# A change to a kernel

A Trainium2 kernel in Tile. Each change is traced through the code before it is run; then its result is given, and at the end why.

## The inputs

From the reference program:

~~~python
D_MODEL = 2048
BATCH = 1
SEQ = 256
DEPTH = 2
N_MIXERS = 3
ROPE_THETA = 500000.0
ROPE_FRACTION = 4
Q_BLOCK = 128
NORM_EPS = 1e-6
ADA_CHUNKS = 6
FFN_HIDDEN = -(-8 * D_MODEL // (3 * 256)) * 256
DA_HEADS = D_MODEL // 128
DA_QK_DIM = 64
DA_V_DIM = 2 * DA_QK_DIM
DA_Q_COLS = DA_HEADS * 2 * DA_QK_DIM
DA_IN = 2 * DA_Q_COLS + DA_HEADS * DA_V_DIM
SSD_INNER = 2 * D_MODEL
SSD_HEAD_DIM = 64
SSD_HEADS = SSD_INNER // SSD_HEAD_DIM
SSD_GROUPS = 8
SSD_HPG = SSD_HEADS // SSD_GROUPS
SSD_STATE = 128
SSD_CONV = 4
SSD_CHUNK = 128
SSD_CONV_DIM = SSD_INNER + 2 * SSD_GROUPS * SSD_STATE
SSD_IN = SSD_INNER + SSD_CONV_DIM + SSD_HEADS
SA_HEADS = D_MODEL // 128
SA_KV_HEADS = 4
SA_HEAD_DIM = 128
SA_REP = SA_HEADS // SA_KV_HEADS
IDX_HEADS = 16
IDX_DIM = 64
TOPK_MAX = 256
SA_IN = SA_HEADS * SA_HEAD_DIM + 2 * SA_KV_HEADS * SA_HEAD_DIM + IDX_HEADS * IDX_DIM + IDX_DIM + IDX_HEADS
kernel_name = 'hybrid_diffattn_ssd_dsa_block'
~~~

The reference program's inputs, by name, type and shape:

~~~text
x: float32 [1, 256, 2048]
c: float32 [1, 2048]
positions: int32 [1, 256]
norm1_g: float32 [2, 2048]
norm2_g: float32 [2, 2048]
ada_w: float32 [2, 2048, 12288]
ada_b: float32 [2, 12288]
ffn_w_gate_up: float32 [2, 2048, 11264]
ffn_w_down: float32 [2, 5632, 2048]
da_w_in: float32 [1, 2048, 6144]
da_w_out: float32 [1, 2048, 2048]
da_q_norm_g: float32 [1, 64]
da_k_norm_g: float32 [1, 64]
da_lambda_q1: float32 [1, 64]
da_lambda_k1: float32 [1, 64]
da_lambda_q2: float32 [1, 64]
da_lambda_k2: float32 [1, 64]
da_subln_g: float32 [1, 128]
ssd_w_in: float32 [1, 2048, 10304]
ssd_conv_w: float32 [1, 4, 6144]
ssd_conv_b: float32 [1, 6144]
ssd_dt_bias: float32 [1, 64]
ssd_a_log: float32 [1, 64]
ssd_d_skip: float32 [1, 64]
ssd_norm_g: float32 [1, 4096]
ssd_w_out: float32 [1, 4096, 2048]
sa_w_in: float32 [0, 2048, 4176]
sa_w_out: float32 [0, 2048, 2048]
sa_q_norm_g: float32 [0, 128]
sa_k_norm_g: float32 [0, 128]
sa_idx_k_norm_g: float32 [0, 64]
~~~

## The kernel

This version passes the check below. Parts that the changes do not touch are left out, as marked.

~~~python
import math
from collections import deque
from contextlib import ExitStack
import concourse.bass as bass
import concourse.tile as tile
from concourse import mybir
from concourse.bass_isa import ReduceOp
from concourse.masks import make_identity
from concourse._compat import with_exitstack
F32 = mybir.dt.float32
F32R = mybir.dt.float32r
BF16 = mybir.dt.bfloat16
# ... lines 13 to 16 left out
PSUM = bass.MemoryType.PSUM
D = 2048
T = 256
F = 5632
EPS = 1e-6
NEG = -1.0e30
INV_FREQ = [1.0, 0.1939227432012558, 0.03760603070259094, 0.007292664609849453,
            0.0014142135623842478, 0.00027424818836152554, 5.3182957344688475e-05,
            1.0313385246263351e-05]
LAMBDA_INIT = 0.8 - 0.6 * math.exp(-0.3 * 0)
# ... lines 27 to 33 stand in the diff
    "da_w_in": [(c, 512) for c in range(0, 6144, 512)],
    "da_w_out": [(c, 512) for c in range(0, 2048, 512)],
    "ffn_w_gate_up": [(c, 512) for c in range(0, 11264, 512)],
    "ffn_w_down": [(c, 512) for c in range(0, 2048, 512)],
    "ssd_w_in": [(c, 512) for c in range(0, 8704, 512)] + [(8704, 384), (9088, 384), (9472, 384), (9856, 448)],
    "ssd_w_out": [(c, 512) for c in range(0, 2048, 512)],
}
GRANULES = [(0, 256), (256, 256), (512, 512), (1024, 512), (1536, 512)]
LAG = 2
class Laid:
    def __init__(self, ap, name, rows, layer=0):
        self.ap, self.pieces = ap, PIECES[name]
        self.at, n = {}, 0
        for col, w in self.pieces:
            self.at[col] = n, w
# ... lines 49 to 51 left out
    def unit(self, row, col, n):
        at, w = self.at[col]
        assert w == n and row % 256 == 0
        return bass.AP(tensor=self.ap.tensor, offset=self.ap.offset + self.base + row * self.width + 256 * at,
                       ap=[[2 * n, 128], [1, 2 * n]])
def lay(w, name):
    import numpy as np
    parts = []
    for m in w:
        blocks = [m[:, c:c + n].reshape(-1, 2, 128, n).transpose(0, 2, 1, 3).reshape(m.shape[0] // 256, -1)
                  for c, n in PIECES[name]]
        parts.append(np.concatenate(blocks, axis=1).reshape(-1))
    return np.ascontiguousarray(np.concatenate(parts)[None, :])
# ... lines 65 to 73 stand in the diff
    c1 = math.floor(r * 512.0) / 512.0
    r -= c1
    c2 = math.floor(r * 2.0 ** 21) / 2.0 ** 21
    r -= c2
    c3 = math.floor(r * 2.0 ** 33) / 2.0 ** 33
    return c1, c2, c3, r - c3
@with_exitstack
def block_kernel(ctx: ExitStack, tc: tile.TileContext, x, c, positions, norm1_g, norm2_g, ada_w, ada_b,
                 ada_m,
# ... lines 83 to 85 left out
    ffn_gu, ffn_dn, da_in, da_out, ssd_in, ssd_out = (
        [Laid(ap, name, rows, layer) for layer in range(2)]
        for ap, name, rows in ((ffn_gu, "ffn_w_gate_up", D), (ffn_dn, "ffn_w_down", F), (da_in, "da_w_in", D),
                               (da_out, "da_w_out", D), (ssd_in, "ssd_w_in", D), (ssd_out, "ssd_w_out", 2 * D)))
    pe, act, dve, pool, sp = nc.tensor, nc.scalar, nc.vector, nc.gpsimd, nc.sync
# ... lines 91 to 107 left out
    const = ctx.enter_context(tc.tile_pool(name="const", bufs=1))
    rawp = ctx.enter_context(tc.tile_pool(name="rawp", bufs=RAW_BUFS))
    wp = ctx.enter_context(tc.tile_pool(name="wp", bufs=W_BUFS))
    actp = ctx.enter_context(tc.tile_pool(name="actp", bufs=4))
    rowp = ctx.enter_context(tc.tile_pool(name="rowp", bufs=1))
    t2 = ctx.enter_context(tc.tile_pool(name="t2", bufs=4))
    sm = ctx.enter_context(tc.tile_pool(name="sm", bufs=16))
    psum = ctx.enter_context(tc.tile_pool(name="psum", bufs=4, space=PSUM))
    ctx.enter_context(tc.manual_schedule())
    def bank(tag):
        return psum.tile([128, 512], F32, tag=tag, name=tag, bufs={"mm": 4, "wk": 3, "po": 1}[tag])
    def tmp(name="tmp"):
# ... lines 120 to 125 stand in the diff
    lagging = []
    waiting = {"u": 0}
    limit = {"u": W_BUFS}
    jobs = deque()
    ripe = deque()
    ada = {"rate": 0.0, "acc": 0.0}
    free = {"wk": 3, "po": 1, "epi": EPI, "e0": 3, "e1": 1, "on": 1}
# ... lines 133 to 136 left out
    def give(what, n=1):
        free[what] += n
    active = []
    pending = deque()
    def start(gen):
        if next(gen, StopIteration) is not StopIteration:
            active.append(gen)
        return gen
    gap = {"n": 0}
    hurry = []
    def step_all():
        for g in list(active):
            if next(g, StopIteration) is StopIteration:
                active.remove(g)
        gap["n"] -= 1
        if pending and gap["n"] <= 0 and pending[0][0]():
            _, g, n = pending.popleft()
            gap["n"] = n
            if next(g, StopIteration) is not StopIteration:
                active.append(g)
    def room():
        if not ada.get("metered"):
            return True
        if max(load["dve"] + 1200.0 * len(ripe), load["dma"]) > load["pe"] + ada["metered"]:
# ... lines 161 to 163 left out
    def tick():
# ... lines 165 to 172 left out
        ada["acc"] = min(ada["acc"] + ada["rate"], 4.0)
        for k in ("dve", "dma"):
            load[k] = max(load[k], load["pe"] - 4000.0)
        while ada["acc"] >= 1.0 and jobs and room():
            jobs.popleft()()
            ada["acc"] -= 1.0
        if not jobs:
            ada["acc"] = 0.0
        step_all()
# ... lines 182 to 188 left out
    def flush_steps():
        while active or pending:
            step_all()
    def step_until(gen):
        while gen in active:
            step_all()
# ... lines 195 to 209 left out
    def call(fn):
        fifo.append(("c", fn))
    def split_unit(w, row, col, n, p=wp):
        raw = rawp.tile([128, 2, 512], F32, tag="raw", name="raw")
        load["dma"] += 1270.0
        sp.dma_start(raw.rearrange("p a n -> p (a n)")[:, :2 * n], w.unit(row, col, n))
        raw = raw.rearrange("p a n -> p (a n)")[:, :2 * n].rearrange("p (a n) -> p a n", n=n)
        wh = p.tile([128, 2, 512], F32R, tag="wh", name="wh", bufs=W_BUFS)
        wl = p.tile([128, 2, 512], F32R, tag="wl", name="wl", bufs=W_BUFS)
        act.copy(wh[:, :, :n], raw)
        low_parts()
        lagging.append(lambda: dve.tensor_tensor(wl[:, :, :n], raw, wh[:, :, :n].bitcast(F32),
# ... lines 222 to 226 left out
    def push_unit(w, row, col, n, mm):
# ... lines 228 to 231 left out
        fifo.append(("u", lambda: mm(u)))
    def load_raw(ap):
        raw = rawp.tile([128, 2, 512], F32, tag="raw", name="raw").rearrange("p a n -> p (a n)")
        sp.dma_start(raw, ap)
        return raw
    def push_raw(ap, fn):
        while len(stream) > 3:
            stream.popleft()[1]()
        raw = load_raw(ap)
        stream.append([LAG, lambda: fn(raw)])
    def products(ps, hl, half, w, n, first, last):
        h, l = hl
        wh, wl = w
        for a in range(2):
            k = 2 * half + a
            pe.matmul(ps[:, :n], h[:, k, :], wh[:, a, :n], start=first and a == 0, stop=False)
            pe.matmul(ps[:, :n], h[:, k, :], wl[:, a, :n], start=False, stop=False)
            pe.matmul(ps[:, :n], l[:, k, :], wh[:, a, :n], start=False, stop=last and a == 1)
    def feature_products(bk, hl, half, w, n, first, last):
        h, l = hl
        wh, wl = w
        for a in range(2):
            k = 2 * half + a
            for v, m in ((wh, h), (wh, l), (wl, h)):
                for f in range(n // 128):
                    o = (f % 2) * 256
                    pe.matmul(bk()[f // 2][:, o:o + 256], v[:, a, f * 128:(f + 1) * 128],
                              m[:, k, :], start=first and a == 0 and v is wh and m is h and f % 2 == 0,
                              stop=last and a == 1 and v is wl, skip_group_check=True)
    class Banks:
        def __init__(self, tags=("mm", "mm")):
            self.tags = tags
            self.b = None
        def __call__(self):
            if self.b is None:
                self.b = [bank(t) for t in self.tags]
            return self.b
    tail = []
    def push_features(bk, hq, w, row, col, n, first, last):
        def run(u, half):
            feature_products(bk, hq(), half, u, n, first and half == 0, last and half == 1)
        for half in range(2):
            push_unit(w, row + half * 256, col, n, lambda u, half=half: run(u, half))
    def push_k4(bk, hq, w, row, col, n, first, last, keep=False, between=None):
        def run(u, half):
            def block(b):
                products(bk()[b], hq()[b], half, u, n, first and half == 0, last and half == 1)
            if keep:
                tail.append(block)
                return 0
            for b in range(2):
                block(b)
                if hurry and b == 0:
                    step_all()
# ... lines 286 to 297 left out
    def split_act(parts):
        h, l = act_tiles()
        for at, src in parts:
            act.copy(at(h), src)
            dve.tensor_tensor(at(l), src, at(h).bitcast(F32), op=ALU.subtract)
        return blocks((h, l))
    ident = const.tile([128, 128], F32, name="ident")
    make_identity(nc, ident)
    class Columns:
        def __init__(self, groups, st, queue):
            self.groups = groups
            self.st = st
            for i, (_, aps) in enumerate(groups):
                r = 0
                for a in aps:
                    queue.dma_start(self.st[r:r + a.shape[0], i, :], a)
                    r += a.shape[0]
        def finish(self, i):
            t = self.groups[i][0]
            n = t.shape[1]
            ps = bank("wk")
            pe.transpose(ps[:, :n], self.st[:n, i, :], ident[:n, :n])
            dve.tensor_copy(t, ps[:, :n])
    gcols = const.tile([128, 65], F32, name="gcols")
    bias_cols = [const.tile([128, 64], F32, name=f"bias{l}") for l in range(2)]
    bias_rows = ada_b.rearrange("l (v k p) -> l v k p", v=6, p=128)
    crows = rowp.tile([16, 128], F32, tag="acc", name="crows", bufs=2)
    sp.dma_start(crows, c.rearrange("o (k p) -> (o k) p", p=128))
    cols0 = Columns([
                     (gcols, [norm1_g.rearrange("l (k p) -> (l k) p", p=128),
                              norm2_g.rearrange("l (k p) -> (l k) p", p=128), subln_g]),
                     (bias_cols[0], [bias_rows[0, v:v + 2].rearrange("v k p -> (v k) p") for v in (0, 3)]),
                     (bias_cols[1], [bias_rows[1, v:v + 2].rearrange("v k p -> (v k) p") for v in (0, 3)])],
                    actp.tile([128, 8, 128], F32, tag="ah", name="stage"), act)
    xt = [const.tile([128, D], F32, name=f"x_{b}") for b in range(2)]
    xq = [[xt[b][:, q * 512:(q + 1) * 512] for q in range(4)] for b in range(2)]
    ones = const.tile([128, 1], F32, name="ones")
# ... lines 335 to 342 stand in the diff
    subc = const.tile([128, 1], F32, name="subc")
    def rstd_of(ss, n, count, name, out=None):
        v = small(n, name) if out is None else out
        pool.tensor_scalar(v, ss, 1.0 / count, EPS, op0=ALU.mult, op1=ALU.add)
        pool.tensor_tensor(v, v, neghalf[:, :n], op=ALU.pow)
        return v
    ssq = [[const.tile([128, 4], F32, name=f"ssq_{l}_{b}") for b in range(2)] for l in range(2)]
# ... lines 350 to 353 left out
    def ada_job(layer, vec, finish, gate=False):
        st = {}
        last = 16 if gate else 15
        def unit(hf, k):
            def run():
                col = vec * D + hf * 1024
                raw = rawp.tile([128, 2, 512], F32, tag="raw", name="raw")
                rv = raw.rearrange("p a n -> p (a n)")
                load["dma"] += 1270.0
                if k == 16:
                    sp.dma_start(rv, bcast(ada_b[layer, col:col + 1024], 1024))
                else:
                    sp.dma_start(rv, ada_w[layer, k * 128:(k + 1) * 128, col:col + 1024])
                def use():
                    if k == 0:
                        st["acc"] = rowp.tile([128, 1024], F32, tag="acc", name="acc", bufs=2)
                        dve.tensor_scalar(st["acc"], rv, cT[:, 0:1], None, op0=ALU.mult)
                    else:
                        acc = st["acc"]
                        dve.scalar_tensor_tensor(acc, rv, 1.0 / 128.0 if k == 16 else cT[:, k:k + 1], acc,
                                                 op0=ALU.mult, op1=ALU.add)
                    if k == last:
                        acc = st["acc"]
                        ripe.append([1, lambda: finish(acc, hf)])
                ripe.append([RIPE, use])
            return run
        for hf in range(2):
            for k in range(last + 1):
                jobs.append(unit(hf, k))
    sums = tc.dram_tile([2, 8, 128], F32, name="sums")
    def to_cols(acc, finish, hf):
        def steps():
            if ada.get("by_pool"):
                row = rowp.tile([128, D], F32, tag="gate", name="row")
                for i in range(2):
                    o = slice(i * 512, i * 512 + 512)
                    pool.partition_all_reduce(row[:, o], acc[:, o], 128, ReduceOp.add)
                pool.dma_start(sums[hf].rearrange("k p -> (k p)")[None, :], row[0:1, 0:1024])
                t = tmp("sums")[:8, :128]
                pool.dma_start(t, sums[hf])
                for _ in range(10):
                    yield
                yield from take("wk")
                ps = bank("wk")
                pe.transpose(ps[:, :8], t, ident[:8, :8])
                yield
                finish(ps[:, :8])
                give("wk")
                return
            yield from take("wk")
            ps = bank("wk")
            for k in range(8):
                pe.matmul(ps[:, k:k + 1], acc[:, k * 128:(k + 1) * 128], ones, start=True, stop=True)
            yield
            finish(ps[:, :8])
            give("wk")
        active.append(steps())
    def fin_shift(key, bias):
        t = mods["T", key] = const.tile([128, 16], F32, name=f"sh{key}")
        def f(acc, hf):
            sl = slice(8 * hf, 8 * hf + 8)
            to_cols(acc, lambda ps: dve.tensor_tensor(t[:, sl], ps, bias[:, sl], op=ALU.add), hf)
        return f
    def fin_scale(key, bias, g):
        t = mods["S", key] = const.tile([128, 16], F32, name=f"sc{key}")
        def f(acc, hf):
            sl = slice(8 * hf, 8 * hf + 8)
            def finish(ps):
                dve.tensor_tensor(t[:, sl], ps, bias[:, sl], op=ALU.add)
                dve.scalar_tensor_tensor(t[:, sl], t[:, sl], 1.0, g[:, sl], op0=ALU.add, op1=ALU.mult)
            to_cols(acc, finish, hf)
        return f
    def fin_gate(key):
        def f(acc, hf):
            if hf == 0:
                mods["G", key] = rowp.tile([128, D], F32, tag="gate", name="gate")
# ... lines 430 to 434 left out
    class Norm:
# ... lines 436 to 439 left out
        def rstd(self, b):
            s = small(1, "ssum")
            dve.tensor_reduce(s, ssq[self.par][b], axis=AX.X, op=ALU.add)
            self.r[b] = rstd_of(s, 1, D, "rstd")
# ... lines 444 to 450 left out
        def transposes(self, b, q, xn, tag="wk"):
            ps = bank(tag)
# ... lines 453 to 455 left out
        def finish(self, b, q, on_act=False, later=False):
            ps = self.ps.pop((b, q))
            hm = tmp("hm")
            if q not in self.whole:
                self.whole[q] = act_tiles()
                self.h[q] = blocks(self.whole[q])
            h, l = self.h[q][b]
            hm3 = hm.rearrange("p (k t) -> p k t", k=4)
            for a in range(2):
                for i in (2 * a, 2 * a + 1):
                    k = 4 * q + i
                    o, p = hm3[:, i, :], ps[:, i * 128:(i + 1) * 128]
                    if on_act:
                        act.activation(o, p, AF.Identity, bias=self.Tm[:, k:k + 1], scale=self.S[:, k:k + 1])
                    else:
                        dve.tensor_scalar(o, p, self.S[:, k:k + 1], self.Tm[:, k:k + 1],
                                          op0=ALU.mult, op1=ALU.add)
            for a in range(2):
                k2 = slice(2 * a, 2 * a + 2)
                act.copy(h[:, k2, :], hm3[:, k2, :])
            def low():
                for a in range(2):
                    k2 = slice(2 * a, 2 * a + 2)
                    dve.tensor_tensor(l[:, k2, :], hm3[:, k2, :], h[:, k2, :].bitcast(F32), op=ALU.subtract)
            if later:
                return low
            low()
# ... lines 483 to 487 left out
        def push(self, w, col, n, bk, features=False, after=None):
            for q in range(4):
                self.push_q(q, w, col, n, bk, features)
                if after and q == 1:
                    call(after)
    def ahead_unit(end, i):
        w, col, n = end["next"]
        end.setdefault("xs", []).append(split_unit(w, i * 256, col, n, end["xp"]))
    def cross(end, norm, w, col, n, bk, leave):
        resid, xs = end["resid"], end["xs"]
        def first(b, q, halves=(0, 1)):
# ... lines 499 to 513 left out
        norm.finish(0, 0)
        low = norm.finish(0, 1, True, True)
# ... lines 516 to 524 left out
        first(0, 0)
        first(0, 1, (0,))
# ... lines 527 to 529 left out
        first(0, 1, (1,))
        norm.finish(1, 0)
        low = norm.finish(1, 1, True, True)
        low2 = norm.finish(0, 2, False, True)
# ... lines 534 to 538 left out
        first(1, 0)
        first(1, 1, (0,))
        norm.transposes(1, 2, xn2)
        first(1, 1, (1,))
        leave()
        norm.finish(1, 2, True)
# ... lines 545 to 547 left out
        norm.finish(0, 3)
        low_parts()
        norm.finish(1, 3, True)
    def residual(ps, b, ch, gate, par, final=False):
        t = tmp("res")
        dve.tensor_tensor(t, ps, gate[:, ch * 512:(ch + 1) * 512], op=ALU.mult)
        dve.tensor_tensor(xq[b][ch], xq[b][ch], t, op=ALU.add)
        if final:
            q = sp if ch == 3 else pool
# ... lines 557 to 559 left out
    def residuals(bk, ch, key, par, final=False, blocks=(0, 1)):
# ... lines 561 to 563 left out
    dc = ph.enter_context(tc.tile_pool(name="dc", bufs=1))
    op_ = ph.enter_context(tc.tile_pool(name="op", bufs=8))
    pha = ExitStack()
    dp = pha.enter_context(tc.tile_pool(name="dp", bufs=1))
    for b in range(2):
        sp.dma_start(xt[b], x[0, b * 128:(b + 1) * 128, :])
    wide = rowp.tile([128, D], F32, tag="gate", name="junk")
    rx = []
    def row_scale(b):
        s = small(1, "ssum")
        act.activation(wide, xt[b], AF.Square, accum_out=s)
        rx.append(rstd_of(s, 1, D, "rstd"))
    row_scale(0)
    ps = bank("wk")
# ... lines 578 to 584 stand in the diff
    pool.memset(c32m, 1.0 / 32.0)
    gate0 = mods["G", "m0"] = rowp.tile([128, D], F32, tag="gate", name="gate")
    posi = dc.tile([128, 2], I32, name="posi")
    pool.dma_start(posi, positions.rearrange("o (b t) -> t (o b)", t=128))
    gbs, gcol = {}, {}
    for nm, g in (("q", q_g), ("k", k_g)):
        gbs[nm] = dc.tile([128, 16], F32, name=f"gb{nm}")
        pool.dma_start(gbs[nm], bcast(g[0], 16))
# ... lines 593 to 599 stand in the diff
    def rotary_tables():
        posf = dc.tile([128, 2], F32, name="posf")
        dve.tensor_copy(posf, posi)
        ang = dc.tile([128, 2, 8], F32, name="ang")
        for i in range(8):
            dve.tensor_scalar(ang[:, :, i], posf, INV_FREQ[i], None, op0=ALU.mult)
        lm = tmp("lm")[:, :128].rearrange("p (i d) -> p i d", i=2)
        dve.tensor_tensor(lm, lv[:, 0:4:2, :], lv[:, 1:4:2, :], op=ALU.mult)
        dve.tensor_reduce(ls, lm, axis=AX.X, op=ALU.add)
        yield
        parts = two_pi_parts()
        trig = []
        for name, off in (("sin", 0.0), ("cos", 0.25)):
            t = dc.tile([128, 2, 8], F32, name=name)
            kk = dc.tile([128, 2, 8], F32, name=name + "k")
            kh = dc.tile([128, 2, 8], F32, name=name + "h")
# ... lines 616 to 623 left out
            for p in parts[:3]:
# ... lines 625 to 628 left out
            dve.scalar_tensor_tensor(t, kk, -parts[3], t, op0=ALU.mult, op1=ALU.add)
# ... lines 630 to 632 left out
            trig.append(t)
# ... lines 634 to 640 left out
        dve.tensor_scalar(nlam, nlam, -LAMBDA_INIT, None, op0=ALU.add)
        for nm, sc in (("q", 0.125), ("k", 1.0)):
            gb, gc = gbs[nm], gcol[nm]
            A = dc.tile([128, 2, 16], F32, name=f"A{nm}")
            Bt = dc.tile([128, 2, 16], F32, name=f"B{nm}")
            g1 = gb[:, None, 0:8].to_broadcast([128, 2, 8])
            g2 = gb[:, None, 8:16].to_broadcast([128, 2, 8])
            dve.tensor_tensor(A[:, :, 0:8], cos, g1, op=ALU.mult)
            dve.tensor_tensor(A[:, :, 8:16], cos, g2, op=ALU.mult)
# ... lines 650 to 652 left out
            tabs[nm] = (A, Bt)
# ... lines 654 to 659 left out
    nlam = dc.tile([128, 1], F32, name="nlam")
    negm = []
    for qb in range(2):
        m = dc.tile([128, 512], BF16, name=f"negm{qb}")
# ... lines 664 to 668 left out
        negm.append(m)
    identb = dc.tile([128, 128], BF16, name="identb")
    dve.tensor_copy(identb, ident)
    S0 = const.tile([128, 16], F32, name="S0")
    T0 = const.tile([128, 16], F32, name="T0")
    xT = [dp.tile([128, 4, 256], F32, tag=t, name=f"x{t}", bufs=2) for t in ("qT", "qT", "kT", "kT")]
    whole, hq = {}, {}
    def turn_x(q):
        for b in range(2):
            xn = tmp("xn")
            dve.tensor_scalar(xn, xq[b][q], rx[b], None, op0=ALU.mult)
            ps = bank("wk")
            for i in range(4):
                pe.transpose(ps[:, i * 128:(i + 1) * 128], xn[:, i * 128:(i + 1) * 128], ident)
            act.copy(xT[q][:, :, b * 128:(b + 1) * 128], ps.rearrange("p (k t) -> p k t", k=4))
    def modulate(gi):
        f, n = GRANULES[gi]
        for k in range(f // 128, (f + n) // 128, 2):
# ... lines 687 to 691 left out
            k2 = slice(2 * half, 2 * half + 2)
# ... lines 693 to 696 left out
            act.copy(h[:, k2, :], hm)
# ... lines 698 to 700 left out
    def item(vec, f, u):
        at = ((vec * 8 + f // 256) * 4 + u) * 131072
        return bass.AP(tensor=ada_m.tensor, offset=ada_m.offset + at, ap=[[1024, 128], [1, 1024]])
    def sums_of(vec, f, n, tag):
        st, items = {}, []
        def use(raw, sub, u):
            if sub == 0 and u == 0:
                st["ps"] = bank(tag)
            o = sub * 256
            for a in range(4):
                k = 4 * u + a
                pe.matmul(st["ps"][32 * a:32 * a + 32, o:o + 256], cT32[:, k, :], raw[:, a * 256:(a + 1) * 256],
                          start=(u == 0), stop=(u == 3), tile_position=(0, 32 * a), skip_group_check=True)
            if u == 3 and o + 256 == n:
                st["sb"] = tmp("adasb")
                act.copy(st["sb"][:, :n], st["ps"][:, :n])
        for sub in range(n // 256):
            for u in range(4):
                items.append((item(vec, f + 256 * sub, u), lambda raw, sub=sub, u=u: use(raw, sub, u)))
        return st, items
    def granule(gi):
        f, n = GRANULES[gi]
        sl = slice(f // 128, (f + n) // 128)
        nk = n // 128
        out_ = []
        for vec in range(2):
            st, items = sums_of(vec, f, n, ("po", "wk")[vec])
# ... lines 728 to 734 stand in the diff
                    dve.scalar_tensor_tensor(t[:, sl], t[:, sl], 1.0, n1c[0][:, sl], op0=ALU.add, op1=ALU.mult)
# ... lines 736 to 752 stand in the diff
    part = {}
    ready = {}
    def epilogue(nm, dst, n, src):
        A, Bt = tabs[nm]
        yield from take("epi")
        sqs = []
        for b in range(2):
            sq = tmp("sq")
            act.activation(sq, src[b], AF.Square)
            sqs.append(sq)
# ... lines 763 to 765 left out
        for b in range(2):
            ss = small(8, "qss")
            dve.tensor_reduce(ss, sqs[b].rearrange("p (g d) -> p g d", d=64), axis=AX.X, op=ALU.add)
            rs.append(rstd_of(ss, 8, 64, "qr", rq[hg][b] if nm == "q" else None))
# ... lines 770 to 777 left out
        for b in range(2):
            rt = dp.tile([128, 8, 16], F32, tag="rt", name="rt", bufs=2)
# ... lines 780 to 783 left out
            rts.append(rt)
        yield
        for b in range(2):
            dve.tensor_tensor(q3[b][:, :, 0:16], q3[b][:, :, 0:16],
                              A[:, b, None, :].to_broadcast([128, 8, 16]), op=ALU.mult)
            dve.tensor_tensor(q3[b][:, :, 0:16], q3[b][:, :, 0:16], rts[b], op=ALU.add)
        yield
        for b in range(2):
            yield from take("wk")
            ps = bank("wk")
# ... lines 794 to 801 left out
    def complete(n):
# ... lines 803 to 806 left out
        def steps():
            while hg >= 2 and begun[hg - 2] < 3:
                yield
            nm = "qk"[i]
            dst = dp.tile([128, 4, 256], F32, tag=f"{nm}T", name=f"{nm}T", bufs=2)
            yield from epilogue(nm, dst, n, part[n])
        start(steps())
# ... lines 814 to 816 left out
    index = {k: n for n, k in enumerate(keys)}
    def attend(hg, qb, heads):
# ... lines 819 to 822 left out
        sc = [bank("wk"), bank("wk")]
        s3 = [t.rearrange("p (h k) -> p h k", k=nk) for t in sc]
        for cc in range(2):
            pe.matmul(sc[cc], identb, negm[qb], start=True, stop=False, skip_group_check=True)
        for i, h in enumerate(heads):
            for cc in range(2):
                r = slice(64 * cc, 64 * cc + 64)
                pe.matmul(s3[cc][:, i, :], qT[r, h, qb * 128:(qb + 1) * 128], kT[r, h, :nk], start=False,
                          stop=(i == nh - 1), skip_group_check=True)
# ... lines 832 to 840 left out
        for cc in range(2):
# ... lines 842 to 848 left out
            e.append(ex)
# ... lines 850 to 863 left out
        ps = bank("wk")
# ... lines 865 to 870 left out
        act.copy(a, p3)
# ... lines 872 to 876 left out
        if heads[0] == 0:
            yield from take("po")
            pos[hg, qb] = bank("po")
# ... lines 880 to 882 left out
        for i, h in enumerate(heads):
# ... lines 884 to 890 left out
        yield from take("on")
# ... lines 892 to 894 left out
        for h in range(4):
            hs = slice(h * 128, (h + 1) * 128)
# ... lines 897 to 904 left out
        on = dp.tile([128, 512], F32, tag="on", name="on", bufs=1)
        for h in range(4):
            hs = slice(h * 128, (h + 1) * 128)
            act.mul(on[:, hs], po[:, hs], r[:, h:h + 1])
# ... lines 909 to 911 left out
        ps = bank("wk")
        for h in range(4):
            pe.transpose(ps[:, h * 128:(h + 1) * 128], on[:, h * 128:(h + 1) * 128], ident)
        give("on")
# ... lines 916 to 919 left out
        act.activation(oh, ps3, AF.Copy, scale=subc)
        dve.scalar_tensor_tensor(ol, ps3, subc, oh.bitcast(F32), op0=ALU.mult, op1=ALU.subtract)
        give("wk")
        oT[hg].append((oh, ol))
    for hg in range(4):
        for qb, heads in ((0, (0, 1, 2, 3)), (1, (0, 1)), (1, (2, 3))):
            pending.append((lambda hg=hg: index[hg, 0] in ready and index[hg, 1] in ready,
                            attend(hg, qb, heads), PACE))
    rq = [[dc.tile([128, 8], F32, name=f"rq{hg}_{b}") for b in range(2)] for hg in range(4)]
    hold = {}
    def put_aside(n, bk):
        hg, i = keys[n]
        fresh = n not in part
        if fresh:
            tag = ("oh", "ol", "v")[i]
            part[n] = [(dp if i == 2 else op_).tile([128, 4, 128], F32, tag=tag, name=f"part{tag}",
                                                    bufs=8).rearrange("p a n -> p (a n)") for b in range(2)]
        for b in range(2):
            if fresh:
                act.copy(part[n][b], bk[b])
            else:
                dve.tensor_tensor(part[n][b], part[n][b], bk[b], op=ALU.add)
    def push_step(n, half, first, last):
        hg, i = keys[n]
        if first:
            hold[n] = Banks()
        bk, q = hold[n], half // 2
        def run(u):
# ... lines 948 to 953 stand in the diff
    A, B = 8, 12
    order = [(n, 0) for n in range(A)] + [(n, 0) for n in range(A, B)]
    order += [(n, 1) for n in range(B - 1, A - 1, -1)] + [(n, 1) for n in range(A)]
    order += [(n, h) for n in range(A - 1, -1, -1) for h in (2, 3)]
# ... lines 958 to 964 stand in the diff
            if m == n:
                return len(others) < 2
            others.add(m)
        return False
# ... lines 969 to 992 stand in the diff
                (ap, use), finish = todo.popleft()
# ... lines 994 to 1012 stand in the diff
        if last:
# ... lines 1014 to 1021 stand in the diff
    aside = [xq[0][2], xq[0][3]]
    def until_output(g):
        while len(oT[g]) < 2:
            step_all()
    def keep_sum():
        for b in range(2):
            act.copy(aside[b], bks[0]()[b])
    def read_x(b, qs):
# ... lines 1030 to 1035 stand in the diff
            ps = (bks[ch] if ch else rest)()[b]
            if ch == 0:
                dve.tensor_tensor(aside[b], aside[b], ps, op=ALU.add)
                ps = aside[b]
            residual(ps, b, ch, mods["G", "m0"], 1)
        if ch == 0:
            read_x(0, (2, 3))
    def attention_over():
        flush_steps()
        hurry.clear()
        read_x(1, range(4))
        pha.close()
        phx = end["phx"] = ExitStack()
        end["xp"] = phx.enter_context(tc.tile_pool(name="xp0", bufs=1))
    for ch, g in [(ch, g) for ch in range(3) for g in range(3)]:
        if ch == 0:
            call(lambda g=g: until_output(g))
# ... lines 1053 to 1058 stand in the diff
        push_k4(bks[ch] if ch else rest, lambda g=g: oT[g], wo, g * 512, ch * 512, 512, ch == 0 or ch == 3 and g == 0,
                g == 3, ch == 3 and g >= 2, between=lambda ahead=ahead: [ahead_unit(end, i) for i in ahead])
        if (ch, g) in ((0, 3), (2, 3), (3, 0)):
            call(lambda i={0: 1, 2: 0, 3: 2}[ch]: add_sums(i))
    def leave_da():
        end["phx"].close()
        ph.close()
    def dump(end):
# ... lines 1067 to 1072 left out
        for b in range(2):
            sp.dma_start(out[0, b * 128:(b + 1) * 128, :], xt[b])
    end.update(resid=lambda b: residuals(bks[3], 3, "m0", 1, blocks=(b,)), leave=leave_da)
# ... lines 1076 to 1078 left out
    def ffn(layer, end, first_jobs, final):
        key = f"f{layer}"
        st = {}
# ... lines 1082 to 1084 left out
        def enter():
# ... lines 1086 to 1088 left out
            st["low"] = low.enter_context(tc.tile_pool(name=f"low{layer}", bufs=1))
            st["top"] = top.enter_context(tc.tile_pool(name=f"top{layer}", bufs=1))
            first_jobs()
            ada.update(rate=len(jobs) / 164, metered=0, by_pool=True)
        aT = []
        def gate_done(bk, sg):
            for b in range(2):
                t = tmp("sg")
                act.activation(t, bk()[b], AF.Silu)
                sg.append(t)
        def up_done(j, bk, sg):
            for b in range(2):
                dve.tensor_tensor(sg[b], sg[b], bk()[b], op=ALU.mult)
            def rest():
                yield
                t = st["top" if j < 6 else "low"].tile([128, 4, 256], F32, name=f"aT_{j}")
                for b in range(2):
                    ps = bank("wk")
                    for i in range(4):
                        pe.transpose(ps[:, i * 128:(i + 1) * 128], sg[b][:, i * 128:(i + 1) * 128], ident)
                    act.copy(t[:, :, b * 128:(b + 1) * 128], ps.rearrange("p (k t) -> p k t", k=4))
                aT.append(t)
            active.append(rest())
# ... lines 1112 to 1115 left out
        for j in range(11):
# ... lines 1117 to 1122 left out
            call(lambda bk=bk, sg=sg: gate_done(bk, sg))
            bk = Banks()
            norm.push(wgu, F + j * 512, 512, bk, after=(lambda: split(0)) if j == 10 else None)
            call(lambda j=j, bk=bk, sg=sg: up_done(j, bk, sg))
            if layer == 0 and j in (2, 4):
                call(ssd_load if j == 2 else ssd_finish)
        nxt = {"next": (ssd_in[0], 9856, 448)}
        def down():
            flush_jobs()
            ada_job(layer, 5, fin_gate(key), gate=True)
            ada["rate"] = 34 / 72
        def free_top():
            top.close()
            if not final:
                phx = ExitStack()
                nxt["xp"] = phx.enter_context(tc.tile_pool(name=f"xp{layer + 1}", bufs=1))
                nxt["leave"] = lambda: (phx.close(), low.close())
        call(down)
        bks = [Banks(t) for t in (("mm", "mm"), ("mm", "mm"), ("wk", "wk"), ("wk", "po"))]
        order = [(j, ch) for j in range(9) for ch in range(4)]
        order += [(j, ch) for j in (9, 10) for ch in range(3)] + [(9, 3), (10, 3)]
        for j, ch in order:
            if (j, ch) == (0, 2):
                call(flush_steps)
# ... lines 1147 to 1149 left out
            if ch == 0 and j < 10:
                call(lambda j=j: split(j + 1))
            if (j, ch) == (6, 0):
                call(free_top)
            if j == 10 and ch < 3:
                if ch == 0:
                    call(flush_jobs)
                call(lambda ch=ch: residuals(bks[ch], ch, key, 0, final))
# ... lines 1158 to 1167 left out
    def ssd_consts():
        const2 = ctx.enter_context(tc.tile_pool(name="const2", bufs=1))
        for nm, n in (("cw0", 96), ("cw1", 96), ("cb", 80), ("dsk", 64), ("aneg", 64), ("dtb", 64)):
            H[nm] = const2.tile([128, n], F32, name=nm)
    def ssd_load():
        cwv = conv_w[0].rearrange("w (k p) -> (w k) p", p=128)
        H["cols"] = Columns([(H["cw0"], [cwv[0:96]]), (H["cw1"], [cwv[96:192]]),
                             (H["cb"], [conv_b[0].rearrange("(k p) -> k p", p=128),
                                        ssd_ng[0].rearrange("(k p) -> k p", p=128)])],
                            rawp.tile([128, 8, 128], F32, tag="raw", name="stage"), pool)
        for nm, v in (("dsk", d_skip), ("aneg", a_log), ("dtb", dt_bias)):
            act.dma_start(H[nm], bcast(v[0], 64))
    def ssd_finish():
        for i in range(3):
            H["cols"].finish(i)
# ... lines 1183 to 1193 left out
    ph, phd, phb, phq = [ExitStack() for _ in range(4)]
# ... lines 1195 to 1197 left out
    def enter():
        end["leave"]()
        S["y0"] = ph.enter_context(tc.tile_pool(name="y0", bufs=1))
        sd = phd.enter_context(tc.tile_pool(name="sd", bufs=1, side="right"))
# ... lines 1202 to 1206 left out
        S["gp"] = phd.enter_context(tc.tile_pool(name="gp", bufs=1, side="right"))
        bp = S["bp"] = phb.enter_context(tc.tile_pool(name="bp", bufs=1, side="right"))
# ... lines 1209 to 1215 left out
        ada_job(1, 2, fin_gate("m1"), gate=True)
        ada.update(rate=0.0)
# ... lines 1218 to 1232 left out
    def conv_tokens(banks, n, dst, cts):
        for b in range(2):
            act.copy(dst[:, :, b * 128:(b + 1) * 128], banks[b][:, :n * 128].rearrange("p (k c) -> p k c", k=n))
        yield
        def transposes(p):
            ps = bank("wk")
# ... lines 1239 to 1244 left out
        ps = transposes(0)
# ... lines 1246 to 1256 left out
    def step_sizes(ps):
# ... lines 1258 to 1283 left out
        ps = bank("wk")
# ... lines 1285 to 1295 left out
        ps = bank("wk")
# ... lines 1297 to 1299 left out
        at = bp.tile([64, 256], F32, name="at")
        dve.tensor_copy(at, ps[0:64, 0:256])
        give("wk")
        yield
        sp.dma_start(acd, at)
    def state_products():
        bc, cb, tri = S["bc"], S["cb"], S["tri"]
        for g in range(8):
            yield from take("wk")
            ps = bank("wk")
# ... lines 1310 to 1314 left out
            act.copy(cb[:, g, 128:256], ps[:, 128:256])
# ... lines 1316 to 1319 left out
        S["y1"] = ph.enter_context(tc.tile_pool(name="y1", bufs=1))
        S["gq"] = phq.enter_context(tc.tile_pool(name="gq", bufs=1, side="right"))
# ... lines 1322 to 1327 left out
    def x_steps(g, banks):
# ... lines 1329 to 1331 left out
        for b in range(2):
            yield from take("wk")
            ps = bank("wk")
# ... lines 1335 to 1345 left out
    def load_decay(g):
        abc = S["abc", g] = S["gq"].tile([128, 8, 256], F32, tag="abc", name="abc")
        sp.dma_start(abc, bass.AP(tensor=acd.tensor, offset=acd.offset + 8 * g * 256,
                                  ap=[[0, 128], [256, 8], [1, 256]]))
    def y_steps(g, banks):
# ... lines 1351 to 1368 left out
        def intra(b):
            py = bank("wk")
# ... lines 1371 to 1381 left out
        while xg[g] in active:
# ... lines 1383 to 1396 left out
        pi = bank("po")
# ... lines 1398 to 1402 left out
        ss = [small(1, "yss") for _ in range(2)]
# ... lines 1404 to 1417 left out
        r.append(rstd_of(ss[1], 1, 512, "yr"))
        yT = S["yT", g] = S["y0" if g < 4 else "y1"].tile([128, 2, 4, 128], F32, name=f"yT{g}")
        for b in range(2):
            yield from take("wk")
            ps = bank("wk")
# ... lines 1423 to 1435 left out
    for col, n in ((9856, 448), (8192, 512), (8704, 384), (9088, 384), (9472, 384)):
# ... lines 1437 to 1441 left out
        def take_bc(bk=bk, n=n, col=col):
# ... lines 1443 to 1445 left out
            if n == 448:
                gens.append(step_sizes(bk()))
# ... lines 1448 to 1455 left out
        call(take_bc)
# ... lines 1457 to 1461 left out
    call(lambda: ada.update(rate=len(jobs) / ADA_UNITS))
    for g in range(8):
# ... lines 1464 to 1469 left out
        call(take_x)
# ... lines 1471 to 1474 left out
        call(take_z)
    wo = ssd_out[0]
    nxt = {"next": (ffn_gu[1], 0, 512)}
    def free_work():
# ... lines 1479 to 1481 left out
        nxt["xp"] = phx.enter_context(tc.tile_pool(name="xp_s", bufs=1))
        nxt["leave"] = lambda: (phx.close(), ph.close())
    order = [(g, ch) for g in range(8) for ch in (0, 1)] + [(g, ch) for g in range(6) for ch in (2, 3)]
    order += [(6, 2), (7, 2), (6, 3), (7, 3)]
    bks = [Banks(t) for t in (("mm", "mm"), ("mm", "mm"), ("wk", "wk"), ("wk", "po"))]
    seen = []
    for g, ch in order:
# ... lines 1489 to 1494 left out
    for g, ch in order:
# ... lines 1496 to 1518 left out
def kernel(**inputs):
# ... lines 1520 to 1524 left out
    for name in _INS:
        if name == "ada_m":
            a = lay_mods(inputs["ada_w"][0])
        elif name in PIECES:
# ... lines 1529 to 1532 left out
        args.append(nc.dram_tensor(f"in_{name}", a.shape, mybir.dt.from_np(a.dtype), kind="ExternalInput").ap())
# ... lines 1534 to 1538 left out
~~~

## The check

Each version is built for the chip and then run in the instruction-level simulator with its race detector on. The run must end, and the outputs must be finite and agree with the reference within bounds. A version can fail by a data race, a semaphore race, a deadlock, NaN or inf, wrong values, a read of memory that it has not written, or a refusal by the build. The simulator fills memory that was never written with NaN and refuses most reads of bytes that still belong to an earlier tile. Tile gives a tile its slot at its first write; tiles of one tag take their slots in the order in which the code first writes them, while other ready work may be reordered; a deadlock over slots is found when the kernel is built.

## Change 1, to the kernel above

~~~diff
--- before.py
+++ after.py
@@ -27,7 +27,7 @@
 RAW_BUFS = 7
 W_BUFS = 4
 RIPE = 1
-PACE = 4
+PACE = 5
 EPI = 3
 ADA_UNITS = 140
 PIECES = {
@@ -65,9 +65,9 @@
 def lay_mods(w):
     import numpy as np
     parts = []
-    for v in range(3):
-        for f in range(v * D, v * D + D, 256):
-            parts.append(w[:, f:f + 256].reshape(4, 4, 128, 256).transpose(0, 2, 1, 3).reshape(-1))
+    for v, kt, n in ((0, 4, 256), (1, 4, 256), (2, 8, 128)):
+        for f in range(v * D, v * D + D, n):
+            parts.append(w[:, f:f + n].reshape(16 // kt, kt, 128, n).transpose(0, 2, 1, 3).reshape(-1))
     return np.ascontiguousarray(np.concatenate(parts)[None, :])
 def two_pi_parts():
     r = 2.0 * math.pi
@@ -120,6 +120,8 @@
         return t2.tile([128, 512], F32, tag="t2", name=name)
     def small(n, name="sm"):
         return sm.tile([128, 8], F32, tag="sm", name=name)[:, :n]
+    def small128(name):
+        return t2.tile([128, 512], F32, tag="t2", name=name)[:, :128]
     def bcast(ap1, n):
         return bass.AP(tensor=ap1.tensor, offset=ap1.offset, ap=[[0, 128], [1, n]])
     fifo = deque()
@@ -335,8 +337,6 @@
     pool.memset(ones, 1.0)
     neghalf = const.tile([128, 16], F32, name="neghalf")
     pool.memset(neghalf, -0.5)
-    c32 = const.tile([128, 1], F32, name="c32")
-    pool.memset(c32, 1.0 / 32.0)
     n1c = [gcols[:, 0:16], gcols[:, 16:32]]
     n2c = [gcols[:, 32:48], gcols[:, 48:64]]
     b_cols = {(l, v): bias_cols[l][:, 16 * i:16 * i + 16] for l in range(2) for i, v in enumerate((0, 1, 3, 4))}
@@ -578,7 +578,7 @@
     pe.transpose(ps[:, :16], crows, ident[:16, :16])
     cT = const.tile([128, 16], F32, name="cT")
     act.activation(cT, ps[:, :16], AF.Silu)
-    cT32 = dp.tile([128, 512], F32, tag="on", name="cT32", bufs=1).rearrange("p (k m) -> p k m", m=32)
+    cT32 = dp.tile([128, 512], F32, name="cT32").rearrange("p (k m) -> p k m", m=32)
     dve.tensor_copy(cT32, cT[:, :, None].to_broadcast([128, 16, 32]))
     row_scale(1)
     c32m = dp.tile([128, 128], F32, name="c32m")
@@ -593,7 +593,7 @@
         gcol[nm] = dc.tile([128, 1], F32, name=f"gc{nm}")
         for cc in range(2):
             pool.dma_start(gcol[nm][64 * cc:64 * cc + 64, :], g[0].rearrange("(d o) -> d o", o=1))
-    lv = dc.tile([128, 4, 64], F32, name="lv")
+    lv = dp.tile([128, 512], F32, tag="on", name="lv", bufs=1)[:, :256].rearrange("p (i d) -> p i d", d=64)
     for i, v in enumerate((lq1, lk1, lq2, lk2)):
         pool.dma_start(lv[:, i, :], bcast(v[0], 64))
     ls = dc.tile([128, 2], F32, name="ls")
@@ -728,7 +728,7 @@
             def finish(vec=vec, st=st):
                 ps2 = bank("wk")
                 for i in range(nk):
-                    pe.matmul(ps2[:, i:i + 1], st["sb"][:, i * 128:(i + 1) * 128], c32, start=True, stop=True)
+                    pe.matmul(ps2[:, i:i + 1], st["sb"][:, i * 128:(i + 1) * 128], c32m[:, 0:1], start=True, stop=True)
                 t = S0 if vec else T0
                 dve.tensor_tensor(t[:, sl], ps2[:, :nk], b_cols[0, vec][:, sl], op=ALU.add)
                 if vec:
@@ -736,17 +736,35 @@
                     modulate(gi)
             out_ += [(it, None) for it in items[:-1]] + [(items[-1], finish)]
         return out_
-    def gate_items():
-        out_ = []
-        for ch in range(4):
-            st, items = sums_of(2, ch * 512, 512, "wk")
-            def finish(ch=ch, st=st):
-                ps2 = bank("wk")
-                pe.matmul(ps2, c32m, st["sb"], start=True, stop=True)
-                o = slice(ch * 512, ch * 512 + 512)
-                dve.tensor_tensor(gate0[:, o], gate0[:, o], ps2, op=ALU.add)
-            out_ += [(it, None) for it in items[:-1]] + [(items[-1], finish)]
-        return out_
+    gate = {"next": 0, "raws": []}
+    def gate_load():
+        c = gate["next"]
+        if c < 16 and not gate["raws"]:
+            gate["next"] += 1
+            for u in range(2):
+                at = (64 + 2 * c + u) * 131072
+                gate["raws"].append(load_raw(bass.AP(tensor=ada_m.tensor, offset=ada_m.offset + at,
+                                                     ap=[[1024, 128], [1, 1024]])))
+    def gate_sum():
+        if not gate["raws"]:
+            return
+        raws, gate["raws"] = gate["raws"], []
+        c = gate["next"] - 1
+        ps = bank("mm")
+        for u, raw in enumerate(raws):
+            for a in range(8):
+                k, g = 8 * u + a, a % 4
+                pe.matmul(ps[32 * g:32 * g + 32, 0:128], cT32[:, k, :], raw[:, a * 128:(a + 1) * 128],
+                          start=(k < 4), stop=(k >= 12), tile_position=(0, 32 * g), skip_group_check=True)
+        sb = small128("gsum")
+        act.copy(sb, ps[:, 0:128])
+        def steps():
+            yield
+            pe.matmul(ps[:, 128:256], c32m, sb, start=True, stop=True, skip_group_check=True)
+            yield
+            o = slice(c * 128, c * 128 + 128)
+            dve.tensor_tensor(gate0[:, o], gate0[:, o], ps[:, 128:256], op=ALU.add)
+        active.append(steps())
     oT = [[] for _ in range(4)]
     wi = da_in[0]
     keys = [(0, 0), (0, 1), (0, 2), (1, 0), (1, 1), (1, 2), (2, 0), (2, 1), (2, 2), (3, 0), (3, 1), (3, 2)]
@@ -948,6 +966,8 @@
             assert half in made_halves
             for b in range(2):
                 products(bk()[b], hq[q][b], half % 2, u, 512, first, last)
+                if hurry and b == 0:
+                    step_all()
         push_unit(wi, half * 256, i * D + hg * 512, 512, run)
         if last:
             call(lambda: put_aside(n, bk()))
@@ -958,7 +978,7 @@
     order += [(n, h) for n in range(A) for h in (4, 5)]
     order += [(n, h) for n in (A - 1, A - 2) for h in (6, 7)]
     order += [(n, h) for n in range(A - 2) for h in (6, 7)]
-    order += [(n, h) for n in range(A, B) for h in (2, 3, 4, 5, 6, 7)]
+    order += [(n, h) for n in (A + 1, A + 2, A, A + 3) for h in (2, 3, 4, 5, 6, 7)]
     def stays(at):
         n, others = order[at][0], set()
         for m, _ in order[at + 1:]:
@@ -969,24 +989,25 @@
     first = granule(0)
     raws = [load_raw(it[0]) for it, _ in first[:6]]
     for q in range(4):
-        turn_x(q)
+        if q < 3:
+            turn_x(q)
+        if q == 2:
+            for k in range(3):
+                cols0.finish(k)
+            dve.tensor_scalar(subc, gcols[:, 64:65], 1.0 - LAMBDA_INIT, None, op0=ALU.mult)
         for i in (2 * q, 2 * q + 1):
             first[i][0][1](raws[i])
         if q == 0:
             raws += [load_raw(it[0]) for it, _ in first[6:]]
-        if q == 2:
-            for k in range(3):
-                cols0.finish(k)
-            dve.tensor_scalar(subc, gcols[:, 64:65], 1.0 - LAMBDA_INIT, None, op0=ALU.mult)
-    sp.dma_start(gate0, bcast(ada_b[0, 2 * D:3 * D], D))
+    for _, finish in first:
+        if finish:
+            finish()
+    turn_x(3)
     ada_job(0, 3, fin_shift("f0", b_cols[0, 3]))
     ada_job(0, 4, fin_scale("f0", b_cols[0, 4], n2c[0]))
-    gates = gate_items()
     todo = deque()
-    for gi, n in ((1, 10), (2, 2), (3, 8), (4, 12)):
+    for gi in range(1, 5):
         todo.extend(granule(gi))
-        todo.extend(gates[:n])
-        del gates[:n]
     def ada_items(n):
         for _ in range(n):
             if todo:
@@ -994,19 +1015,17 @@
                 push_raw(ap, use)
                 if finish:
                     stream.append([LAG + 1, finish])
-    for _, finish in first:
-        if finish:
-            call(finish)
     open_ = set()
-    pace = 0.0
     for at, (n, half) in enumerate(order):
-        pace += 1.5
-        ada_items(int(pace))
-        pace -= int(pace)
+        if at % 2 == 1:
+            ada_items(2)
         if at == 2:
             call(lambda: active.append(rotary_tables()))
-        if at == 56:
-            call(lambda: ada.update(rate=1.1))
+            sp.dma_start(gate0, bcast(ada_b[0, 2 * D:3 * D], D))
+        if at == 4:
+            call(lambda: ada.update(rate=0.55))
+        if at == 60:
+            call(lambda: hurry.append(1))
         last = not stays(at)
         push_step(n, half, n not in open_, last)
         open_.add(n)
@@ -1014,8 +1033,12 @@
             open_.discard(n)
             if not any(m == n for m, _ in order[at + 1:]):
                 call(lambda n=n: complete(n))
+                call(gate_sum)
+            elif at >= 43:
+                call(gate_sum)
+        if at >= 42:
+            call(gate_load)
     wo = da_out[0]
-    call(lambda: hurry.append(1))
     bks = {ch: Banks() for ch in range(4)}
     rest = Banks(("wk", "wk"))
     end = {"next": (ffn_gu[0], 0, 512)}
@@ -1030,6 +1053,7 @@
         for q in qs:
             pool.dma_start(xq[b][q], x[0, b * 128:(b + 1) * 128, q * 512:(q + 1) * 512])
     def add_sums(ch):
+        assert gate["next"] == 16 and not gate["raws"], gate["next"]
         if ch == 2:
             flush_jobs()
         for b in range(2):
@@ -1053,6 +1077,8 @@
         push_k4(bks[ch], lambda g=g: oT[g], wo, g * 512, ch * 512, 512, g == 0, g == 2 and ch == 0)
         if (ch, g) == (0, 2):
             call(keep_sum)
+        if ch < 2 and g in (0, 2):
+            call((gate_load, gate_sum)[g // 2])
     call(attention_over)
     for ch, g in ((1, 3), (0, 3), (2, 3), (3, 0), (3, 1), (3, 2), (3, 3)):
         ahead = {(3, 0): (0,), (3, 1): (1,), (3, 2): (2,), (3, 3): (3,)}.get((ch, g), ())
~~~

### Trace

1. The diff in order.
- `PACE` goes from 4 to 5, the gap between attention generators.
- `lay_mods` stores gate vector 2 as 16 column blocks of 128, each with two groups of 8 k-tiles.
- `small128` is a 128-column view of tag `t2` (4 slots).
- `c32` goes; `finish` in `granule` reads `c32m[:, 0:1]`.
- `cT32` gets its own `dp` slot; `lv` moves from `dc` into the `dp` tag `on` (1 slot).
- `gate_items` (two `wk` banks per chunk) becomes `gate_load`/`gate_sum` (two `raw` slots, one `mm` bank, one `t2` slot).
- `push_step` steps generators between its two blocks once `hurry` is set.
- The last four projections run in the order 9, 10, 8, 11.
- The prologue moves `cols0.finish`, the granule 0 finishes and `turn_x(3)`; the `gate0` load moves to `at == 2`.
- Items come two per odd step; `ada` starts at step 4 with rate 0.55; `hurry` starts at 60.
- Calls to the gate functions and an assert are added.

2. Layout of vector 2. The reshape `(2, 8, 128, 128).transpose(0, 2, 1, 3)` gives 131072 elements per group u, 1024 per partition, with k-tile a at `a*128`. Vectors 0 and 1 fill 2*8*4 = 64 such blocks, so `at = (64 + 2*c + u) * 131072` starts at vector 2. For c=15, u=1 the block is 95, the last of 96. `k = 8*u + a` pairs with `cT32[:, k, :]`. The numbers match.

3. Arithmetic and bits in `gate_sum`. Quadrant g receives k = g, g+4, g+8, g+12; start is at k<4 and stop at k>=12, so each quadrant has one start. The Trainium skill's PSUM page states that a `first_mm` clears bits of the bank only on the quadrants written, so four open groups in different quadrants do not disturb each other. Each quadrant holds 32 equal rows; `c32m` of 1/32 adds the four partial sums. The second matmul goes to columns 128:256, after `act.copy` through the data in `sb`; its bit clear touches no live accumulation. VectorE then reads one PSUM operand and SBUF `gate0`, which is legal, and the bank is used by one engine at a time.

4. Does every gate chunk get loaded and summed before the assert? Step indices: 0–11 half 0, 12–23 half 1, 24–39 halves 2 and 3, 40–55 halves 4 and 5, 56–59 projections 7 and 6, 60–71 projections 0–5, 72–95 the last four. Loads begin at 42. Closing steps from 43 on are 43, 45, 47, 49, 51, then 57, 59 (6 stays open at 53 and 7 at 55), then 61 to 71 odd (six), then 77, 83, 89, 95: 17 sums. The first consumes the load from step 42; each later one consumes the load issued at the preceding close. Chunk 15 is summed at 89, and the 95 call returns at once. The later calls in the output loop find `next == 16` and no raws, so they allocate no bank. The assert holds.

5. Can the extra `mm` bank block? At 51 the gate takes one of four; projection 6 takes two at 52; projection 7 needs two at 54, the second being the gate's slot. The gate's generator needs three steps; units 52 and 53 each carry one tick before 54 runs, and the third step, the VectorE add, needs no matmul of unit 54. At 57, 6 holds two, 7 has just been copied out, and the gate takes one of 7's. No new bank pair is requested until 0 at 60. From there to step 95 one group at a time is open. The build sees no cycle here.

6. Can the two gate `raw` slots, held up to six steps (71 to 77), starve the other five? In the same kernel `ssd_load` takes a `raw` slot at j=2 and reads it at j=4 across many units, so slots are not taken strictly in rotation. At steps 43–55 the holders are two gate raws, about two stream raws, one ripe ada raw and a lagging unit: six of seven. After 55 `todo` is empty (8+16+16+16 = 56 items, two per odd step, ends at 55). It is tight, yet the count fits; the tick body that ages stream entries is left out.

7. Are halves ready when `assert half in made_halves` runs? Granule 1 ends at step 7 for half 1 at 12. Granule 2's last items are pushed at 23, half 2 is used by unit 24; likewise 39 against 40 and 55 against 56. The finish has lag 3, while units run from a fifo behind their push with up to `W_BUFS` = 4 waiting. The former pace ended granule 2 at step 22, so the margin shrinks by one step there. The fifo's exact depth is left out; the printed lag of 3 against 4 waiting units leaves it in order.

8. Prologue. `first[...]` items need `cT32`, written earlier. The immediate finishes need `b_cols` and `n1c`, filled by `cols0.finish` at q=2; `modulate(0)` needs only `xT[0]`, turned at q=0. The `c32m` memset precedes. `gate0` shares the single `gate` slot with `wide`, last used by `row_scale(1)`; its DMA is emitted at step 2 and the first add at or after 43.

9. `lv` in tag `on`: written by DMA early, read by `lm` in `rotary_tables` from step 2; the next `on` tile belongs to an attention that follows projections 0 and 1. `cT32` now keeps its bytes until `pha.close()`, which `attention_over` runs after all gate sums. Space grows 2 KiB in `dp` and falls 1 KiB in `dc`; the total cannot be formed.

10. Reordering 9, 10, 8, 11. Group 2's attention is admitted on projections 6 and 7 only, while its v (projection 8) now completes at 89 instead of 77, and `hurry` speeds the generators. Does attention wait for v? The lines are left out. The earlier order already put group 3's v last, after its q and k, with the same admission rule, so v had to be awaited there too. Generators only yield, and the fifo proceeds to 89 regardless. The `begun` test for group 3 depends on group 1, whose inputs end at 71.

11. `step_all` between blocks. `bk()` fixes both `mm` tiles before block 0; generators create no `mm` tile, so the first-write order of that tag holds. `gsum` takes one `t2` slot for two steps; squares of an epilogue and the last `adasb` can stand beside it.

12. Weighing. No fault is certain on the printed lines. The riskiest new access is the held gate `raw` pair with its `mm` bank, closed by `if c < 16 and not gate["raws"]`, which limits it to one pair, and by the three-step release. Remaining doubt sits in step 7's margin and step 10's hidden wait. The forecast is that the version passes.

Verdict before the run: it passes the check (chance of passing: 69 in 100).

### Result

The version passed the check. It also gave the right result on a Trainium2 chip.

## Why change 1 passed

A near version deadlocked:

~~~text
DeadlockException: Deadlock detected!
Tile on_3063 (needed by I-3064, InstActivation from kernel.py::928) is waiting for a slot of tag 'on' (without tag= or offset=, a tile's tag is its name) of pool 'dp' (bufs=1); all of that tag's slots are held by cT32_136.
Tile raw_3216 (needed by I-3217, InstDMACopy from kernel.py::217) is waiting for a slot of tag 'raw' (without tag= or offset=, a tile's tag is its name) of pool 'rawp' (bufs=7); all of that tag's slots are held by raw_3011, raw_3051, raw_3053, raw_3095, raw_3143, raw_3174, raw_3203.
If the tiles on a line above must be live at the same time, raise bufs= for their tag or give some of them another tag.
[cut]
~~~

From that version to this one:

~~~diff
--- before.py
+++ after.py
@@ -338,6 +338,4 @@
     neghalf = const.tile([128, 16], F32, name="neghalf")
     pool.memset(neghalf, -0.5)
-    c32 = const.tile([128, 1], F32, name="c32")
-    pool.memset(c32, 1.0 / 32.0)
     n1c = [gcols[:, 0:16], gcols[:, 16:32]]
     n2c = [gcols[:, 32:48], gcols[:, 48:64]]
@@ -581,5 +579,5 @@
     cT = const.tile([128, 16], F32, name="cT")
     act.activation(cT, ps[:, :16], AF.Silu)
-    cT32 = dp.tile([128, 512], F32, tag="on", name="cT32", bufs=1).rearrange("p (k m) -> p k m", m=32)
+    cT32 = dp.tile([128, 512], F32, name="cT32").rearrange("p (k m) -> p k m", m=32)
     dve.tensor_copy(cT32, cT[:, :, None].to_broadcast([128, 16, 32]))
     row_scale(1)
@@ -596,5 +594,5 @@
         for cc in range(2):
             pool.dma_start(gcol[nm][64 * cc:64 * cc + 64, :], g[0].rearrange("(d o) -> d o", o=1))
-    lv = dc.tile([128, 4, 64], F32, name="lv")
+    lv = dp.tile([128, 512], F32, tag="on", name="lv", bufs=1)[:, :256].rearrange("p (i d) -> p i d", d=64)
     for i, v in enumerate((lq1, lk1, lq2, lk2)):
         pool.dma_start(lv[:, i, :], bcast(v[0], 64))
@@ -731,5 +729,5 @@
                 ps2 = bank("wk")
                 for i in range(nk):
-                    pe.matmul(ps2[:, i:i + 1], st["sb"][:, i * 128:(i + 1) * 128], c32, start=True, stop=True)
+                    pe.matmul(ps2[:, i:i + 1], st["sb"][:, i * 128:(i + 1) * 128], c32m[:, 0:1], start=True, stop=True)
                 t = S0 if vec else T0
                 dve.tensor_tensor(t[:, sl], ps2[:, :nk], b_cols[0, vec][:, sl], op=ALU.add)
~~~

`cT32` is read by the sixteen matmuls over `raws` in every `gate_sum` that finds a pair loaded, and those sums now run until the closing step 89. Attention on group 0 can be admitted once projections 0 and 1 are complete, at steps 61 and 63, and then writes an `on` tile of `dp`, tag `on`, `bufs=1`.

The near version kept `cT32` in that tag: `on_3063` waits, with the slot "held by cT32_136". The likely rest of the cycle is that ScalarE, whose order `tc.manual_schedule()` fixes, stalls at the `on` activation, so the later `act.copy(wh...)` calls free no `raw`. `raw_3216` then waits with all seven slots held, and the remaining gate loads and `gate_sum` matmuls, the last readers of `cT32`, cannot come.

The line that prevents it is `cT32 = dp.tile([128, 512], F32, name="cT32")`. Tag `on` now goes to `lv`, read in `rotary_tables` from step 2. The `c32` hunks only reuse `c32m`.

Before the change the shared tag was safe: 56 granule and 32 gate items at 1.5 per step ended at step 58, before group 0 could be admitted. The rule, that a tile needs a released slot of its tag, comes from the message. The cycle over `raw` is an inference, not run in isolation.

The trace in hindsight. The forecast was right. 

Step 9 decided it, giving `lv` an early end and `cT32` a slot until `pha.close()`; it never asked what sharing `on` would do. Step 12 chose the gate `raw` pair as the riskiest access, but its guard `if c < 16 and not gate["raws"]` does not differ in the near version, which still deadlocked. Recounted and right: 17 sums with the last chunk at 89, 56 items ending at 55, block 95.

Steps 5 (ticks on units 52 and 53), 6 (six `raw` holders), 7 (fifo depth), 10 (attention's wait for v) and 11 (tiles live in `t2`) rested on left-out lines or guesses. The pass settles these doubts for the build and the check.

To carry over. When a change delays the last read of a tile, compare that point with the first write of every other tile of the same `bufs=1` tag; if that write now comes earlier and stalls an engine whose order is fixed, as by `tc.manual_schedule()` here, and the readers depend on later work of that engine, Tile reports a slot deadlock.
